# A change to a kernel

A Trainium2 kernel in Tile. Each change is traced through the code before it is run; then its result is given, and at the end why.

## The reference

~~~python
import math
import jax, jax.numpy as jnp
from jax import lax
import numpy as np
D_MODEL = 2048
BATCH = 1
SEQ = 256
DEPTH = 1
N_HEADS = 16
QK_NOPE_DIM = 128
ROPE_DIM = 64
V_HEAD_DIM = 128
Q_LORA_RANK = 512
KV_LORA_RANK = 512
MLA_WIDTH = N_HEADS * V_HEAD_DIM
CONV_WIDTH = D_MODEL
CONV_K = 3
ROPE_THETA = 10000.0
RMS_EPS = 1e-6
BLOCK_Q = 128
IN_SPLIT = [
    Q_LORA_RANK,
    KV_LORA_RANK,
    ROPE_DIM,
    MLA_WIDTH,
    CONV_WIDTH,
    CONV_WIDTH,
    CONV_WIDTH,
    CONV_WIDTH,
    D_MODEL,
    D_MODEL,
]
IN_TOTAL = sum(IN_SPLIT)
kernel_name = "hybrid_mla_shortconv_gated_merge"
def _rmsnorm(x, g):
    xf = x.astype(jnp.float32)
    r = lax.rsqrt(jnp.mean(xf * xf, axis=-1, keepdims=True) + RMS_EPS)
    return (xf * r * g.astype(jnp.float32)).astype(x.dtype)
def _rope_tables(positions):
    inv_freq = ROPE_THETA ** (-jnp.arange(0, ROPE_DIM, 2, dtype=jnp.float32) / ROPE_DIM)
    ang = positions.astype(jnp.float32)[..., None] * inv_freq
    return jnp.cos(ang), jnp.sin(ang)
def _apply_rope(x, cos, sin):
    xf = x.astype(jnp.float32)
    x1, x2 = jnp.split(xf, 2, axis=-1)
    out = jnp.concatenate([x1 * cos - x2 * sin, x1 * sin + x2 * cos], axis=-1)
    return out.astype(x.dtype)
def _causal_mla_attention(q_nope, q_rope, k_nope, k_rope, v):
    b, s, h, _ = q_nope.shape
    nb = s // BLOCK_Q
    scale = 1.0 / math.sqrt(QK_NOPE_DIM + ROPE_DIM)
    qn_blocks = q_nope.reshape(b, nb, BLOCK_Q, h, QK_NOPE_DIM).transpose(1, 0, 2, 3, 4)
    qr_blocks = q_rope.reshape(b, nb, BLOCK_Q, h, ROPE_DIM).transpose(1, 0, 2, 3, 4)
    key_pos = jnp.arange(s, dtype=jnp.int32)
    def one_block(args):
        qn, qr, blk = args
        sc = (jnp.einsum('bqhd,bkhd->bhqk', qn, k_nope)
              + jnp.einsum('bqhr,bkr->bhqk', qr, k_rope)).astype(jnp.float32) * scale
        q_pos = blk * BLOCK_Q + jnp.arange(BLOCK_Q, dtype=jnp.int32)
        mask = key_pos[None, :] <= q_pos[:, None]
        sc = jnp.where(mask[None, None], sc, -jnp.inf)
        p = jax.nn.softmax(sc, axis=-1).astype(v.dtype)
        return jnp.einsum('bhqk,bkhd->bqhd', p, v)
    out = lax.map(one_block, (qn_blocks, qr_blocks, jnp.arange(nb, dtype=jnp.int32)))
    return out.transpose(1, 0, 2, 3, 4).reshape(b, s, h, V_HEAD_DIM)
def setup_inputs(seed: int = 0) -> dict:
    key = jax.random.key(seed)
    ks = jax.random.split(key, 16)
    f32 = jnp.float32
    def w(k, shape, fan_in):
        return jax.random.normal(k, shape, f32) * (fan_in ** -0.5)
    def gain(k, n):
        return 1.0 + 0.02 * jax.random.normal(k, (n,), f32)
    x = jax.random.normal(ks[0], (BATCH, SEQ, D_MODEL), f32)
    start = jax.random.randint(ks[1], (BATCH, 1), 0, 1024, dtype=jnp.int32)
    positions = start + jnp.arange(SEQ, dtype=jnp.int32)[None, :]
    return {
        "x": x,
        "positions": positions,
        "pre_norm_g": gain(ks[2], D_MODEL),
        "w_in": w(ks[3], (D_MODEL, IN_TOTAL), D_MODEL),
        "q_a_norm_g": gain(ks[4], Q_LORA_RANK),
        "w_q_b": w(ks[5], (Q_LORA_RANK, N_HEADS * (QK_NOPE_DIM + ROPE_DIM)), Q_LORA_RANK),
        "kv_a_norm_g": gain(ks[6], KV_LORA_RANK),
        "w_kv_b": w(ks[7], (KV_LORA_RANK, N_HEADS * (QK_NOPE_DIM + V_HEAD_DIM)), KV_LORA_RANK),
        "conv_w": w(ks[8], (CONV_K, CONV_WIDTH), CONV_K),
        "w_o_mla": w(ks[9], (MLA_WIDTH, D_MODEL), MLA_WIDTH),
        "w_o_conv": w(ks[10], (CONV_WIDTH, D_MODEL), CONV_WIDTH),
        "w_out": w(ks[11], (D_MODEL, D_MODEL), D_MODEL),
        "post_norm_g": gain(ks[12], D_MODEL),
    }
def reference(x, positions, pre_norm_g, w_in, q_a_norm_g, w_q_b, kv_a_norm_g, w_kv_b,
              conv_w, w_o_mla, w_o_conv, w_out, post_norm_g):
    b, s, _ = x.shape
    cos, sin = _rope_tables(positions)
    for _layer in range(DEPTH):
        h = _rmsnorm(x, pre_norm_g)
        proj = jnp.einsum('bsd,de->bse', h, w_in)
        cuts = [int(c) for c in np.cumsum(IN_SPLIT)[:-1]]
        (q_a, c_kv, k_rope, z_mla, c_in, b_gate, c_gate, z_conv,
         g_mla, g_conv) = jnp.split(proj, cuts, axis=-1)
        q = jnp.einsum('bsr,re->bse', _rmsnorm(q_a, q_a_norm_g), w_q_b)
        q = q.reshape(b, s, N_HEADS, QK_NOPE_DIM + ROPE_DIM)
        q_nope, q_rope = q[..., :QK_NOPE_DIM], q[..., QK_NOPE_DIM:]
        kv = jnp.einsum('bsr,re->bse', _rmsnorm(c_kv, kv_a_norm_g), w_kv_b)
        kv = kv.reshape(b, s, N_HEADS, QK_NOPE_DIM + V_HEAD_DIM)
        k_nope, v = kv[..., :QK_NOPE_DIM], kv[..., QK_NOPE_DIM:]
        q_rope = _apply_rope(q_rope, cos[:, :, None, :], sin[:, :, None, :])
        k_rope = _apply_rope(k_rope, cos, sin)
        attn = _causal_mla_attention(q_nope, q_rope, k_nope, k_rope, v)
        attn = attn.reshape(b, s, MLA_WIDTH) * jax.nn.silu(z_mla)
        y_mla = jnp.einsum('bse,ed->bsd', attn, w_o_mla)
        u = c_gate * c_in
        u_pad = jnp.pad(u, ((0, 0), (CONV_K - 1, 0), (0, 0)))
        conv = sum(conv_w[k] * u_pad[:, k:k + s] for k in range(CONV_K))
        y_conv = jnp.einsum('bse,ed->bsd', b_gate * conv * jax.nn.silu(z_conv), w_o_conv)
        merged = jax.nn.sigmoid(g_mla) * y_mla + jax.nn.sigmoid(g_conv) * y_conv
        out = jnp.einsum('bsd,de->bse', merged, w_out)
        x = x + _rmsnorm(out, post_norm_g)
    return x
_drawn_inputs = setup_inputs
def setup_inputs(seed=0):
    import zlib
    import numpy as np
    out = dict(_drawn_inputs(seed))
    spreads = {}
    factors = {'q_a_norm_g': 8.0, 'kv_a_norm_g': 8.0, 'post_norm_g': 4.103}
    for name, (base, spread) in spreads.items():
        noise = np.random.default_rng([zlib.crc32(name.encode()), seed]).standard_normal(out[name].shape)
        drawn = base * np.exp(spread * noise) if base else spread * noise
        out[name] = __import__('jax').numpy.asarray(drawn.astype(out[name].dtype))
    for name, factor in factors.items():
        out[name] = (out[name] * factor).astype(out[name].dtype)
    return out
~~~

## The kernel

This version passes the check below. Parts that the changes do not touch are left out, as marked.

~~~python
import math
from contextlib import ExitStack
import numpy as np
import concourse.bass as bass
import concourse.tile as tile
from concourse import mybir
from concourse._compat import with_exitstack
from concourse.masks import make_causal_mask, make_identity
F32 = mybir.dt.float32
F32R = mybir.dt.float32r
I32 = mybir.dt.int32
AF = mybir.ActivationFunctionType
ALU = mybir.AluOpType
PSUM = bass.MemoryType.PSUM
P = 128
S = 256
NT = S // P
D = 2048
# ... lines 19 to 49 left out
def _parts_exact(bits, n):
# ... lines 51 to 53 left out
    for _ in range(n):
# ... lines 55 to 57 left out
        out.append(float(c))
# ... lines 59 to 65 left out
def tile_layer(ctx: ExitStack, tc: tile.TileContext, xw, w0, xb, x, pos, pvec, post_g, wc, wz, wcv, wkr, wqk, wqr, wv, cwr, wsq, xf, out):
# ... lines 67 to 79 left out
    dram = ctx.enter_context(tc.tile_pool(name="dram", bufs=1, space=bass.MemoryType.DRAM))
    plan = []
    def add(ap, width=UNIT):
        plan.append((ap, width))
# ... lines 84 to 89 left out
    for h in range(H):
        g, second = divmod(h, HG)
        if g + 1 < NG:
            made[h].append(("a" if second else "r", g + 1))
# ... lines 94 to 101 left out
    for i, j in order:
        if i == "z":
            u_gate[j // 4][j % 4] = add(wz[j // 4, j % 4])
        elif i in ("a", "r", "v"):
# ... lines 106 to 112 left out
    out_order = [(c, k) for c in range(2) for k in range(3)] + [(0, 3), (1, 3)]
    out_order += [(c, k) for c in (2, 3) for k in range(4)]
    u_out = {ck: add(wsq[4, ck[0], ck[1]]) for ck in out_order}
    raws, splits, early = {}, {}, {}
    done = {"raw": 0, "split": 0}
    def load_raw(i):
# ... lines 119 to 124 left out
        elif i in (1, 2):
# ... lines 126 to 135 left out
    def split_unit(i):
        t, w = raws.pop(i), plan[i][1]
        parts = []
        if i == u_kr:
            t = t[:, :w].rearrange("p (k c) -> p k c", k=KD)
            for h in range(2):
# ... lines 142 to 145 left out
                parts.append(both.rearrange("p k j c -> p k (j c)"))
# ... lines 147 to 157 left out
        for h in range(0, w, HALF):
            n = min(HALF, w - h)
            if u_out[3, 0] <= i < u_out[3, 3]:
                both = sraw.tile([P, 2, HALF], F32R, name=f"whl{i}_{h}", tag=SRAW[len(last_parts) % 3], bufs=2)
                last_parts.append(both)
# ... lines 163 to 167 left out
            parts.append((hi, lo))
# ... lines 169 to 179 left out
    def take(i):
        ahead(i)
        return pieces(splits.pop(i))
# ... lines 183 to 251 left out
    lat_f = {n: at_f[:, 4 * i : 4 * i + 4, :].rearrange("p (t k) s -> p t (k s)", t=NT) for i, n in enumerate(("qa", "ckv"))}
# ... lines 253 to 255 left out
    for i, area in enumerate((cv_f[:, :n, :], cv_f[:, n : 2 * n, :], at_f[:, H - n :, :])):
        early[u_qa[3 + i]] = area.rearrange("p k s -> p (k s)")
# ... lines 258 to 262 left out
    def turned(src, via, n, far=None, queue=nc.gpsimd):
# ... lines 264 to 266 left out
        if far is None:
            far = dram.tile([P, P * n], F32, name="far", tag=f"far{n}", bufs=4)[:, :]
# ... lines 269 to 280 left out
    def split_scaled(dst, src, k):
        if k < 3:
            a = nc.vector.tensor_scalar(dst[:, k, :S], src, col("pre_g", k), None, op0=ALU.mult)
# ... lines 284 to 286 left out
        tc.keep_in_program_order(
            nc.vector.scalar_tensor_tensor(
                dst[:, k, S:], src, col("pre_g", k), dst[:, k, :S].bitcast(F32), op0=ALU.mult, op1=ALU.subtract
            )
        )
    def squares(name, chunks):
        ss = temp(f"ss_{name}", (P, NT), tag="rms_s")
        for t, (src, junk) in enumerate(chunks):
# ... lines 295 to 302 left out
    def input_norm():
        ss = squares("x", [(x_tok[:, t, :], x_tok[:, t, :]) for t in range(NT)])
        v = temp("v_x", (P, NT), tag="rms_v")
        nc.vector.tensor_scalar(v[:, :], ss[:, :], 1.0 / D, EPS, op0=ALU.mult, op1=ALU.add)
        inverse_root(r_col[:, :], v[:, :])
        nc.vector.tensor_tensor(r_sq[:, :], r_col[:, :], r_col[:, :], op=ALU.mult)
# ... lines 309 to 311 left out
        far = dram.tile([NT, S // NT], F32, name="far_r")
# ... lines 313 to 324 left out
    def rows(dst):
        tc.keep_in_program_order(nc.vector.tensor_tensor(dst, dst, r_x[:, :], op=ALU.mult))
    tables_pi = temp("ta_i", (P, SQ), I32, 1)
    def tables():
# ... lines 329 to 335 left out
        scale(r[:, :], y[:, :], col("freq"), None, op0=ALU.mult)
        def less(r, n, c):
            scale(y[:, :], n[:, :], c, None, op0=ALU.mult)
# ... lines 339 to 341 left out
        scale(y[:, :], r[:, :], inv, None, op0=ALU.mult)
# ... lines 343 to 347 left out
        scale(n1[:, :], r[:, :], inv, small, op0=ALU.mult, op1=ALU.add)
# ... lines 349 to 351 left out
        yield
        lim = float(np.nextafter(np.float32(math.pi), np.float32(0)))
        tc.keep_in_program_order(nc.vector.tensor_scalar(r[:, :], r[:, :], lim, -lim, op0=ALU.min, op1=ALU.max))
        nc.vector.scalar_tensor_tensor(y[:, :], r[:, :], -1.0, r[:, :], op0=ALU.mult, op1=ALU.max)
        tc.keep_in_program_order(nc.scalar.activation(n2[:, :], r[:, :], AF.Sin))
        tc.keep_in_program_order(nc.scalar.activation(n1[:, :], y[:, :], AF.Sin, bias=hpi[:, :], scale=-1.0))
        yield
# ... lines 359 to 361 left out
        for dst, src in ((cos_t, n1), (sin_t, n2)):
# ... lines 363 to 366 left out
            else:
                tc.keep_in_program_order(
                    nc.gpsimd.tensor_scalar(dst[32:64, :], dst[quarter, :], -1.0, None, op0=ALU.mult)
                )
            copied(dst[64:, :], dst[half, :])
        yield
    def rope(src, dst, keep=False):
        a, b = temp("rp_a", bufs=1), temp("rp_b", bufs=1)
        first = nc.vector.tensor_tensor(a[:, :], src, cos_t[:, :], op=ALU.mult)
        if keep:
            tc.keep_in_program_order(first)
        for q in range(4):
            i, o = slice(32 * q, 32 * q + 32), slice(32 * (q ^ 1), 32 * (q ^ 1) + 32)
            nc.vector.tensor_tensor(b[o, :], src[i, :], sin_t[i, :], op=ALU.mult)
        nc.vector.tensor_tensor(dst, a[:, :], b[:, :], op=ALU.add)
    def latent_products(pss, k, w, wk):
        cols = [x_both[:, k, o : o + P] for o in (0, P, S, S + P)]
        wh, wl_ = w(wk, R)
        for i, ws, first, last in ((0, wh, True, False), (2, wh, False, False), (0, wl_, False, True)):
            for t in range(NT):
                matmul(
                    pss[t][:, :], cols[i + t], ws, start=first and k == 0, stop=last and k == KD - 1
                )
    def latent_norm(name, pss, then=None):
        f = lat_f[name]
        ss = squares(name, [(pss[t][:, :], f[:, t, :]) for t in range(NT)])
        v, r = temp(f"v_{name}", (P, NT), tag="rms_v"), temp(f"r_{name}", (P, NT), tag="rms_r")
        nc.vector.scalar_tensor_tensor(v[:, :], ss[:, :], 1.0 / R, r_sq[:, :], op0=ALU.mult, op1=ALU.mult)
# ... lines 395 to 398 left out
        nc.vector.tensor_tensor(r[:, :], r[:, :], r_col[:, :], op=ALU.mult)
        far = dram.tile([P, NT * R], F32, name=f"far_{name}")
        for t in range(NT):
            nc.scalar.activation(f[:, t, :], pss[t][:, :], AF.Copy, scale=r[:, t : t + 1])
# ... lines 403 to 407 left out
    def latent_split(name, both, g):
        f = lat_f[name].rearrange("p t (i k x) -> p k t i x", i=4, k=KR)
        for k in range(KR):
            hi, lo = (both[:, k, o : o + S].rearrange("p (t i x) -> p t i x", t=NT, i=4) for o in (0, S))
            tc.keep_in_program_order(nc.scalar.activation(hi, f[:, k], AF.Copy, scale=col(g, k)))
            tc.keep_in_program_order(
                nc.vector.scalar_tensor_tensor(lo, f[:, k], col(g, k), hi.bitcast(F32), op0=ALU.mult, op1=ALU.subtract)
# ... lines 415 to 417 left out
    for i in range(KD // 2):
# ... lines 419 to 421 left out
        w = take(u_qa[i])
# ... lines 423 to 425 left out
    for i in range(4):
        w = take(u_ckv[i])
# ... lines 428 to 454 left out
    def narrow(names, w, j, src, **kw):
        pss = [bank(n, **kw) for n in names]
        blocks = [
            (ps, w((j + i) * KR + k, P), src[:, k, :], k == 0, k == KR - 1)
            for i, ps in enumerate(pss) for k in range(KR)
        ]
        first_parts(blocks)
        def rest():
            second_parts(blocks)
            for ps in pss:
                f = temp("f")
                whole(f[:, :], ps)
                yield f
        return rest
    def group_a(g, together=False):
        w = take(u_grp["a", g])
# ... lines 471 to 473 left out
        yield
# ... lines 475 to 479 left out
        for j, f in enumerate(fs):
            split_act(qn[0][:, j, :], qn[1][:, j, :], f[:, :])
        for j, f in enumerate((k or keys())()):
            split_act(kn[:, 0, j, :], kn[:, 1, j, :], f[:, :])
        groups["a", g] = qn, kn
    def group_r(g):
        kw = {} if g else {"tag": "cv", "bufs": 2}
        rest = narrow([f"qr{g}"], take(u_grp["r", g]), 0, qa, **kw)
        yield
# ... lines 489 to 495 left out
    def group_v(v):
        vv = pair("vv", (P, NT, HV * DV))
        w = take(u_grp["v", v])
# ... lines 499 to 505 left out
        yield
# ... lines 507 to 527 left out
    def softmax(h, sc, wide_sc, behind):
# ... lines 529 to 545 left out
        nc.vector.tensor_scalar(nb[:, :], mx[:, :], -SCALE, None, op0=ALU.mult)
# ... lines 547 to 553 left out
        for t in range(NT):
            o = slice(t * P, (2 * t + 1) * P)
            nc.vector.tensor_scalar(p[:, o], p[:, o], rs[:, t : t + 1], None, op0=ALU.mult)
# ... lines 557 to 564 left out
    def values(h, pt):
# ... lines 566 to 572 left out
        yield
# ... lines 574 to 579 left out
        nc.vector.tensor_tensor(at, f[:, :].rearrange("p (t i x) -> p t i x", t=NT, i=4), at, op=ALU.mult)
        if j == HV - 1:
            g = h // HV
            tc.keep_in_program_order(
                nc.gpsimd.dma_start(out=far_at[g][:, :], in_=at_f[:, 4 * g : 4 * g + 4, :].rearrange("p k s -> p (k s)"))
            )
    at_t = at_f[:, :, :].rearrange("p (v t k) s -> p v t (k s)", v=NV, t=NT)
    far_at, far_cv, far_m = (
        [dram.tile([P, NT * 512], F32, name=f"far_{n}{g}") for g in range(4)] for n in ("at", "cv", "m")
    )
    z_ps = {}
    def quarter(pss, w, i):
        for t in range(NT):
            for k4 in range(4):
                k = 4 * i + k4
                a = [x_both[:, k, o + t * P : o + (t + 1) * P] for o in (0, S)]
                product(pss[t][:, :], a, w(k4, 512), k == 0, k == KD - 1)
    def gates(v, i):
        if i == 0:
            z_ps["now"] = [bank(f"z{v}_{t}") for t in range(NT)]
        quarter(z_ps["now"], take(u_gate[v][i]), i)
    def gates_done(v):
        for t in range(NT):
            ps, g, r = z_ps["now"][t], at_t[:, v, t, :], r_col[:, t : t + 1]
            nc.scalar.activation(g, ps[:, :], AF.Sigmoid, scale=r)
            now = nc.vector.scalar_tensor_tensor(g, ps[:, :], r, g, op0=ALU.mult, op1=ALU.mult)
# ... lines 606 to 614 left out
    def channels(h, i):
        if i == 0:
            cv_ps["now"] = [bank(f"cv{h}_{t}", tag="cv", bufs=2) for t in range(NT)]
        quarter(cv_ps["now"], take(u_head[h][i]), i)
        if i == 3:
            channels_done(*divmod(h, 4))
    def channels_done(j, n):
        for t in range(NT):
# ... lines 623 to 625 left out
                nc.scalar.activation(u, ps[:, :], AF.Copy, scale=r)
            elif n == 1:
                nc.vector.scalar_tensor_tensor(u, ps[:, :], r, u, op0=ALU.mult, op1=ALU.mult)
            elif n == 2:
                nc.scalar.activation(w, ps[:, :], AF.Copy, scale=r)
            else:
                g = temp("cg", (P, 512), bufs=1)
                nc.scalar.activation(g[:, :], ps[:, :], AF.Sigmoid, scale=r)
                nc.vector.scalar_tensor_tensor(g[:, :], ps[:, :], r, g[:, :], op0=ALU.mult, op1=ALU.mult)
                nc.vector.tensor_tensor(w, w, g[:, :], op=ALU.mult)
    def channels_join(j, t):
        u, w = cv_t[:, j, t, :], cv_w[:, t, :]
        nc.vector.tensor_tensor(u, u, w, op=ALU.mult)
        via = temp("cw", (P, 512), bufs=2) if t else temp("mv2", (P, 512), bufs=1, tag="mv2x")
        go, _ = turned(u, via, 4, far_cv[j][:, 512 * t : 512 * (t + 1)])
        go()
        return lambda: None
    def taps(j, t):
        u, parts = cv_t[:, j, t, :], []
        def bring(dst, src):
            tc.keep_in_program_order(nc.gpsimd.dma_start(out=dst, in_=src))
        for d in (1, 2):
            m = temp(f"mv{d}", (P, 512), bufs=1, tag=f"mv{d}x")
            if t:
                bring(m[:d, :], cv_t[P - d :, j, 0, :])
            else:
                tc.keep_in_program_order(nc.gpsimd.memset(m[:d, :], 0.0))
            bring(m[d:, :], u[: P - d, :])
            parts.append(m[:, :])
        def tap(d):
            cw = temp("cw", (P, 512), bufs=2)
            bring(cw[:, :], cwr[2 - d : 3 - d, 512 * j : 512 * (j + 1)].to_broadcast([P, 512]))
            return cw
        def join(dst, a, b, op):
            tc.keep_in_program_order(nc.vector.tensor_tensor(dst, a, b, op=op))
        cws = [tap(d) for d in (1, 2)]
        yield
        for a, cw in zip(parts, cws):
            join(a, a, cw[:, :], ALU.mult)
        join(parts[0], parts[0], parts[1], ALU.add)
        cw = tap(0)
        yield
        join(u, u, cw[:, :], ALU.mult)
        join(u, u, parts[0], ALU.add)
        yield
# ... lines 671 to 683 stand in the diff
                    x = area[:, i, k, :]
                    nc.vector.scalar_tensor_tensor(
                        x, x, col("pre_g", KH * i + kq * c + k), r_x[:, :], op0=ALU.mult, op1=ALU.mult
                    )
                yield
            a11, a21 = area[:, 0, :, :P], area[:, 0, :, P:]
            a12, a22 = area[:, 1, :, :P], area[:, 1, :, P:]
            u, w, f7, f3 = (
                cv_f[:, 8 + 2 * i : 10 + 2 * i, :].rearrange("p a (b s) -> p (a b) s", b=2) for i in range(4)
            )
            def tt(o, a, b, op):
                nc.vector.tensor_tensor(o, a, b, op=op)
            def part(n, src, sign=1.0):
                f = early_pool.tile([P, kq, 2, P], F32R, name=f"form{n}_{c}", tag="form", bufs=2)
                hi, lo = f[:, :, 0, :], f[:, :, 1, :]
                nc.scalar.activation(hi, src, AF.Copy, scale=sign)
                if sign == 1.0:
                    nc.vector.tensor_tensor(lo, src, hi.bitcast(F32), op=ALU.subtract)
                else:
                    nc.vector.scalar_tensor_tensor(lo, src, sign, hi.bitcast(F32), op0=ALU.mult, op1=ALU.subtract)
# ... lines 704 to 710 stand in the diff
            for n, src, sign, s in (
                ("11", a11, 1.0, None), ("22", a22, 1.0, None), ("12", a12, 1.0, None), ("5", u, 1.0, (u, a22, a21, ALU.subtract)),
                ("6", w, -1.0, (w, u, a11, ALU.add)), ("7", f7, 1.0, (f7, a11, a21, ALU.subtract)),
                ("3", f3, 1.0, (f3, w, a12, ALU.subtract)),
            ):
                if s:
                    tt(*s)
                go = part(n, src, sign)
                yield
                go()
        while True:
            yield
    form_steps = make_forms()
    tap, coming, ps_by_head = None, [], {}
    def arrive():
        coming.pop(0)()
    def score(h, later=False):
        made_here = scores(h)
        def rest():
            ps_by_head[h], come = made_here(later)
            coming.append(come)
        return rest if later else rest()
    for h in range(H):
        v, at = divmod(h, HV)
        if at == 0:
            for i in range(4):
                gates(v, i)
                if v == 0 and i == 0:
                    ckv_come()
                elif v == 0 and i == 1:
                    key_rope()
                elif v == 0 and i == 2:
                    latent_split("qa", qa, "q_g")
                elif v and i == 0:
                    arrive()
                elif v and i == 1:
                    pt = turn(ps_by_head.pop(h - 1))
                    next(tap)
                elif v and i == 2:
                    o = values(h - 1, pt)
                    next(o)
                    finish_all(make("v", v))
                    score(h)
                    finish_all(o)
            if v:
                next(tap)
            else:
                latent_split("ckv", ckv, "kv_g")
            gates_done(v)
            if v:
                arrive()
        if h == 0:
            ahead(u_grp["r", 0])
            for i in first:
                finish_all(make(*i))
        if at == 2:
            score(h)
        channels(h, 0)
        if h == 0:
            score(h)
        if at in (1, 3) and h < H - 1:
            arrive()
        if at == 0:
            coming.append(gates_turn(v, 0))
        channels(h, 1)
        if at == 0:
            arrive()
            coming.append(gates_turn(v, 1))
        else:
            pt = turn(ps_by_head.pop(h - 1))
        if h == H - 2:
            score(h + 1)
        if at == 2 or h == H - 1:
            next(tap)
        if at == 2:
            arrive()
# ... lines 787 to 793 stand in the diff
        steps = [make(*i, *([at == 3] if i[0] == "a" else [])) for i in made[h]]
        if at:
            steps.append(values(h - 1, pt))
        for g in steps:
            next(g)
        if not at:
            arrive()
            if v:
                coming.append(channels_join(v - 1, 0))
        ahead_by_one = at in (0, 2) and h < H - 2
        if ahead_by_one:
            rest = score(h + 1, later=True)
        finish_all(*steps[::-1])
        if h == H - 1:
            pt = turn(ps_by_head.pop(h))
        channels(h, 3)
        if ahead_by_one:
            rest()
        if at == 2 or h == H - 1:
            next(tap)
        while len(coming) > ahead_by_one and h < H - 1:
            arrive()
        if h == H - 1:
            finish_all(values(h, pt))
        if at == 3:
            coming.append(channels_join(v, 1))
        if at == 1:
            tap = taps(v, 1)
            next(tap)
        elif at == 3 and h + 1 < H or h == H - 2:
            tap = taps(v, 0)
            next(tap)
    coming.append(channels_join(3, 0))
    while coming:
        arrive()
    bstack.close()
    fstack.close()
    estack.close()
    right = ctx.enter_context(ExitStack())
    wides = right.enter_context(tc.tile_pool(name="wides", bufs=1, side="right", reuse_waits="tile"))
    sraw = right.enter_context(tc.tile_pool(name="sraw", bufs=1, side="right", reuse_waits="tile"))
    gstack = ExitStack()
    forms = gstack.enter_context(tc.tile_pool(name="forms", bufs=1, side="right", reuse_waits="tile"))
    SRAW = ("rt", "rb", "rc")
    last_parts = []
    def sum_tile(name, tag):
        return sraw.tile([P, UNIT], F32, name=name, tag=tag, bufs=2)
    def wide(name, tag, bufs=1):
        return wides.tile([P, 512], F32, name=name, tag=tag, bufs=bufs)
    kept = {}
    def keep(key, t):
        kept[key] = dram.tile([P, 512], F32, name="kept_" + "_".join(map(str, key)))
        queue = nc.gpsimd if key[0] == "m" else nc.scalar
        tc.keep_in_program_order(queue.dma_start(out=kept[key][:, :], in_=t[:, :]))
# ... lines 848 to 855 stand in the diff
    def plain(i, pss, both, kk, after=None):
        def load():
            if done["raw"] <= i:
                load_raw(i)
                done["raw"] += 1
        def split():
            if done["split"] <= i:
                split_unit(i)
                done["split"] += 1
            return pieces(splits.pop(i))
        def mm(w):
            if kk == 0:
                pss.extend(bank(f"sq{i}_{t}") for t in range(NT))
            for t in range(NT):
                for k4 in range(4):
                    a = [both(4 * kk + k4)[:, o + t * P : o + (t + 1) * P] for o in (0, S)]
                    product(pss[t][:, :], a, w(k4, 512), kk == 0 and k4 == 0, kk == 3 and k4 == 3)
        unit(load, split, mm, after)
    def block(c, n, both, afters, last):
        pss = []
        out = []
        for kk in range(4):
            plain(u_d[c][n][kk], pss, both, kk, (lambda: last(pss)) if kk == 3 else afters.get(kk))
            out.append(seq.pop())
        return out
    def turned_unit(far, both, first, queue=nc.sync):
        box = []
        def load():
            t = wpool.tile([P, UNIT], F32, name=f"turned{len(seq)}_{first}", tag="raw", bufs=3)
            for i, f in enumerate(far):
                queue.dma_start(out=t[:, i * 1024 : (i + 1) * 1024], in_=f[:, :])
            box.append(t)
        def split():
            for i in range(len(far)):
                for t in range(NT):
                    o = i * 1024 + t * 512
                    split_turned(box[0][:, o : o + 512], both[first + i], t)
        return [load, split, None, None]
    def split_turned(src, both, t):
        ts, lo = slice(t * P, (t + 1) * P), slice(t * P + S, (t + 1) * P + S)
        split_act(quarters(both[:, :, ts]), quarters(both[:, :, lo]), by_rows(src, 4))
    def gate_block(c, n, key, afters):
        def last(pss):
            for t in range(NT):
                g = wide(f"sg{n}_{c}_{t}", "abcd"[2 * n + t])
                nc.scalar.activation(g[:, :], pss[t][:, :], AF.Sigmoid, scale=r_col[:, t : t + 1])
                keep((key, c, t), g)
            if 3 in afters:
                afters[3]()
        return block(c, n, lambda k: x_both[:, k, :], afters, last)
    def branch_block(c, both):
        y = []
        def early():
            for t in range(NT):
                y.append(wide(f"y{c}_{t}", "y", 2))
                again(("gm", c, t), y[t])
        def last(pss):
            if c == 3:
                for t in range(NT):
                    y.append(wide(f"y{c}_{t}", "y", 2))
                    nc.scalar.activation(y[t][:, :], pss[t][:, :], AF.Copy)
                    keep(("y", c, t), y[t])
                return
            early()
            for t in range(NT):
# ... lines 921 to 926 stand in the diff
            g, m = (
                wide(f"v{n}{c}_{t}", "y", 2) if c < 2 else late.tile([P, 512], F32, name=f"v{n}{c}_{t}")
                for n in "gm"
# ... lines 930 to 948 stand in the diff
                go()
        return block(c, 3, lambda k: both[k // 4][:, k % 4, :], {1: soon}, last)
    def paired(c):
        banks, raw, res = {}, {}, {}
        def load(n, k, tag):
            def go():
                t = sum_tile(f"b{c}_{n}_{k}", tag)
                nc.sync.dma_start(out=t[:, :], in_=wsq[n, c, k])
                raw[n, k] = t
            return go
        def split(name, src, plus):
            def go():
                t = raw[src]
                if plus and name[:2] != "V7":
                    nc.vector.tensor_tensor(t[:, :], t[:, :], raw[plus][:, :], op=ALU.add)
                if name[:2] == "V5":
                    k = plus[1]
                    tc.keep_in_program_order(
                        nc.gpsimd.dma_start(out=raw[1, k][:, :], in_=wsq[1, c, 2 + k], accum_op=ALU.add)
                    )
                out = []
                for h in range(2):
                    hi = wpool.tile([P, HALF], F32R, name=f"shi{c}_{name}_{h}", tag="whi", bufs=5)
                    lo = wpool.tile([P, HALF], F32R, name=f"slo{c}_{name}_{h}", tag="wlo", bufs=5)
                    split_act(hi[:, :], lo[:, :], t[:, h * HALF : (h + 1) * HALF])
                    out.append((hi, lo))
                return pieces(out)
            return go
        def mm(b, f, u, first, last):
            tag, bufs = {"X": ("cv", 2), "Z": ("st", 1), "Y": ("o", 1)}[b]
            def go(w):
                if first and u == 0:
                    banks[b] = bank(f"s{b}{c}", tag=tag, bufs=bufs)
                for k4 in range(4):
                    k = 4 * u + k4
                    a = (form[f][:, k, 0, :], form[f][:, k, 1, :])
                    more = {} if first else {"skip_group_check": True}
                    product(banks[b][:, :], a, w(k4, 512), first and k == 0, k == KH - 1, **more)
            return go
        def copy(name, b):
            res[name] = wide(f"s{name}{c}", name)
            nc.scalar.activation(res[name][:, :], banks[b][:, :], AF.Copy)
        def plus(name, b):
            nc.vector.tensor_tensor(res[name][:, :], res[name][:, :], banks[b][:, :], op=ALU.add)
        def gate(name, key, t, sign, src=None):
# ... lines 994 to 1004 left out
            plus("b", "Z")
            gate("b", "gc", 0, -1.0)
        def done_y():
            plus("a", "Y")
            gate("a", "gm", 0, 1.0)
        items = [
            ("Q1", (0, 0), "rt", None, "11", "X", True, False, lambda: copy("a", "X")),
            ("V5", (0, 0), None, (1, 0), "5", "Z", True, False, None),
            ("V6", (0, 0), None, (1, 2), "6", "X", False, False, lambda: copy("b", "X")),
            ("V7", (1, 0), None, (1, 2), "7", "X", False, False, done_c),
            ("V4", (0, 0), None, (0, 2), "22", "X", False, True, done_x),
            ("V3", (1, 2), None, None, "3", "Z", False, True, done_z),
            ("Q2", (0, 2), None, None, "12", "Y", True, True, done_y),
        ]
        loads = {"Q1": ((0, 0), "rt"), "V5": ((1, 0), "rb"), "V6": ((1, 2), "rc"), "V4": ((0, 2), "rb")}
        out = {}
        for name, (n, k), _, p, f, b, first, last, after in items:
            us = []
            for u in range(2):
                ld = None
                if name in loads:
                    (ln, lk), tag = loads[name]
                    ld = load(ln, lk + u, tag)
                us.append([
                    ld, split(f"{name}{u}", (n, k + u), p and (p[0], p[1] + u)), mm(b, f, u, first, last),
                    after if u else None,
                ])
            out[name] = us
        return out
    def interleave(s, after):
        for name in ("Q1", "V5", "V6", "V7", "V4", "V3", "Q2"):
            seq.extend(s[name])
            seq.extend(after.get(name, []))
    bothp = {}
    def both_tiles(n):
        if not bothp:
            xstack.close()
            bothp["pool"] = main.enter_context(tc.tile_pool(name="bothp", bufs=1, reuse_waits="tile"))
        return [bothp["pool"].tile([P, 4, 2 * S], F32R, name=f"{n}_both{i}", tag=f"both{i}", bufs=1) for i in range(4)]
    class Late(list):
        def __init__(self, n):
            self.n = n
        def __getitem__(self, i):
            if not len(self):
                self.extend(both_tiles(self.n))
            return list.__getitem__(self, i)
# ... lines 1051 to 1058 stand in the diff
    s1, s2, s3 = (paired(c) for c in (1, 2, 3))
# ... lines 1060 to 1075 stand in the diff
    def merged_tiles():
        gstack.close()
        nonlocal late
        m_pool["pool"] = right.enter_context(tc.tile_pool(name="merged_pool", bufs=1, side="right", reuse_waits="tile"))
        late = lstack.enter_context(tc.tile_pool(name="late", bufs=1, side="right", reuse_waits="tile"))
        m_b.extend(m_pool["pool"].tile([P, 4, 2 * S], F32R, name=f"m_both{i}") for i in range(4))
    def m_unit(c):
        u = turned_unit(far_m[c : c + 1], m_b, c, nc.gpsimd)
        def after(v):
            old = v[3]
            v[3] = lambda: (old and old(), u[0]())
        return after, u[1]
    b2, b3 = v[2:]
    old_last = s3["Q2"][1][3]
    s3["Q2"][1][3] = lambda: (old_last(), merged_tiles())
    for c, (v, at) in enumerate(((v[1][0], v[1][2]), (b2[0], b2[2]), (b3[0], b3[3]))):
        load_after, m_split = m_unit(c)
        load_after(v)
        old = at[3]
        at[3] = lambda old=old, m_split=m_split: (m_split(), old and old())
    seq.extend(b2 + b3)
    nl = ns = 0
    ready = {}
    for j in range(len(seq)):
        ahead_loads = 0
        while nl < len(seq):
            if nl > j and seq[nl][0]:
                pass
            if sum(1 for q in seq[j + 1 : nl + 1] if q[0]) > 4:
                break
            if seq[nl][0]:
                seq[nl][0]()
            nl += 1
        if nl == len(seq):
            left = sum(1 for q in seq[j + 1 :] if q[0])
            while left + done["raw"] - u_out[0, 0] < 3:
                load_raw(done["raw"])
                done["raw"] += 1
        while ns < min(j + 3, len(seq)):
            ready[ns] = seq[ns][1]()
            ns += 1
        if j + 3 > len(seq) and done["split"] == u_out[0, 0]:
            split_unit(done["split"])
            done["split"] += 1
        w = ready.pop(j)
        if seq[j][2]:
            seq[j][2](w)
        if seq[j][3]:
            seq[j][3]()
    last_m = turned_unit(far_m[3:4], m_b, 3, nc.gpsimd)
    def out_product(ps, t, w, kk):
        ts = slice(t * P, (t + 1) * P)
        for k4 in range(4):
            k = 4 * kk + k4
            m = m_b[kk]
            product(ps[:, :], (m[:, k4, ts], m[:, k4, t * P + S : (t + 1) * P + S]), w(k4, 512), k == 0, k == KD - 1)
    def out_products(pss, w, kk):
        for t in range(NT):
            out_product(pss[t], t, w, kk)
    pss = [[bank(f"out{c}_{t}") for t in range(NT)] for c in range(2)]
    for i, (c, kk) in enumerate(out_order[:3]):
# ... lines 1137 to 1144 stand in the diff
    op = ctx.enter_context(tc.tile_pool(name="op", bufs=1))
    xr = op.tile([P, NT, D], F32, name="xr")
    og = op.tile([P, NT, D], F32, name="og")
    gb = op.tile([P, D], F32, name="gb")
    nc.scalar.dma_start(out=gb[:, :], in_=post_g.to_broadcast([P, D]))
    nc.scalar.dma_start(out=xr[:, :, :], in_=x)
    def out_block(c, t, ps):
        cs = slice(512 * c, 512 * c + 512)
        junk = op.tile([P, 512], F32, name=f"junk{c}_{t}", tag="junk", bufs=2)
        nc.scalar.activation(junk[:, :], ps[:, :], AF.Square, accum_out=ssq[:, t, c : c + 1])
        if c == 3 and t:
            return ps
        og_now = nc.vector.tensor_tensor(og[:, t, cs], ps[:, :], gb[:, cs], op=ALU.mult)
        if c == 3:
            tc.keep_in_program_order(og_now)
    last = []
    def row_norm(t):
        ss, rr = row_s[t], row_r[t]
        nc.scalar.activation(ss[:, :], ssq[:, t, 3:4], AF.Sqrt, scale=1.0 / D, bias=part[:, t : t + 1])
        tc.keep_in_program_order(nc.vector.reciprocal(rr[:, :], ss[:, :]))
        return rr
    def normed(t, a, b, rr):
        cs = slice(a, b)
        r = nc.vector.scalar_tensor_tensor(
            og[:, t, cs], og[:, t, cs], rr[:, 0:1], xr[:, t, cs], op0=ALU.mult, op1=ALU.add
        )
        tc.keep_in_program_order(r)
    def store(t, a, b, src):
        tc.keep_in_program_order(nc.sync.dma_start(out=out[t * P : (t + 1) * P, a:b], in_=src))
    def finish(t):
        rr = row_norm(t)
        for a, b in ((0, 256), (256, 512), (512, 1024), (1024, 1536), (1536, 2048)):
            normed(t, a, b, rr)
            store(t, a, b, og[:, t, a:b])
    def finish_by_two(t, ps):
        fins = [bank(f"fin{i}", tag=tag, bufs=1)[:, :S] for i, tag in enumerate(("st", "o"))]
        cuts = [(512 + S * i, 512 + S * (i + 1)) for i in range(2)]
        for fin, (a, b) in zip(fins, cuts):
            matmul(fin, ident[:, :], xr[:, t, a:b], start=True, stop=False)
        rr = row_norm(t)
        dg = op.tile([P, P], F32, name="dg")
        tc.keep_in_program_order(nc.scalar.activation(dg[:, :], ident[:, :], AF.Copy, scale=rr[:, 0:1]))
        o = op.tile([P, 512], F32, name="o_fin")
        for i, (fin, (a, b)) in enumerate(zip(fins, cuts)):
            matmul(fin, dg[:, :], og[:, t, a:b], start=False, stop=True)
            tc.keep_in_program_order(nc.scalar.activation(o[:, S * i : S * (i + 1)], fin, AF.Copy))
        for a, b in ((0, 256), (256, 512), (1024, 1536)):
            normed(t, a, b, rr)
            store(t, a, b, og[:, t, a:b])
        cs = slice(1536, 2048)
        tc.keep_in_program_order(nc.vector.tensor_tensor(og[:, t, cs], ps[:, :], gb[:, cs], op=ALU.mult))
# ... lines 1196 to 1203 stand in the diff
        for kk in range(4) if c == 2 else (3,):
            out_products(pss[c], take(u_out[c, kk]), kk)
        for t in range(NT):
            out_block(c, t, pss[c][t])
    nc.vector.reduce_sum(part[:, :], ssq[:, :, :3], axis=mybir.AxisListType.X)
    nc.vector.tensor_scalar(part[:, :], part[:, :], 1.0 / D, EPS, op0=ALU.mult, op1=ALU.add)
    pss = [bank(f"out3_{t}") for t in range(NT)]
    for t in range(NT):
        for kk in range(4):
            if t == 0:
                last.append(take(u_out[3, kk]))
            out_product(pss[t], t, last[kk], kk)
        ps = out_block(3, t, pss[t])
        finish_by_two(t, ps) if t else finish(t)
def _cols(w):
    k, n = w.shape
    return np.ascontiguousarray(
        w.reshape(k // P, P, n // P, P).transpose(2, 1, 0, 3)
    ).reshape(n // P, P, k)
def _feat(v):
    return v.reshape(-1, P).T
def kernel(x, positions, pre_norm_g, w_in, q_a_norm_g, w_q_b, kv_a_norm_g, w_kv_b,
           conv_w, w_o_mla, w_o_conv, w_out, post_norm_g):
    import concourse.bacc as bacc
    from concourse.bass_utils import run_bass_kernel_spmd
    arr = lambda a: np.asarray(a)
    x, w_in, w_q_b, w_kv_b = arr(x), arr(w_in), arr(w_q_b), arr(w_kv_b)
    conv_w, w_o_mla, w_o_conv, w_out = arr(conv_w), arr(w_o_mla), arr(w_o_conv), arr(w_out)
    x2 = x.reshape(S, D)
    sizes = [R, R, DR, D, D, D, D, D, D, D]
    cuts = np.cumsum([0] + sizes)
    q_a, c_kv, k_r, z, c_in, b_g, c_g, z_c, g_m, g_c = (
        w_in[:, a:b] for a, b in zip(cuts[:-1], cuts[1:])
    )
    wq = w_q_b.reshape(R, H, DN + DR)
    wkv = w_kv_b.reshape(R, H, DN + DV)
    def grouped(w):
        w = _cols(np.ascontiguousarray(w).reshape(R, -1)).reshape(NG, -1, P, R)
        return np.ascontiguousarray(w.transpose(0, 2, 1, 3)).reshape(NG, P, -1)
    wv = np.ascontiguousarray(wkv[:, :, DN:]).reshape(KR, P, NV, HV * DV)
    wv = np.ascontiguousarray(wv.transpose(2, 1, 0, 3)).reshape(NV, P, -1)
    wqk = np.concatenate([grouped(wq[:, :, :DN]), grouped(wkv[:, :, :DN])], axis=2)
    freq = (10000.0 ** (-np.arange(0, DR, 2) / DR)).astype(np.float32)
    pv = np.zeros((P, PV_N), np.float32)
    cols = {
        "pre_g": _feat(arr(pre_norm_g)), "q_g": _feat(arr(q_a_norm_g)), "kv_g": _feat(arr(kv_a_norm_g)),
# ... lines 1250 to 1255 left out
    arrays = {
# ... lines 1257 to 1278 left out
        "xf": xt.reshape(2, KD // 2, P, S).transpose(0, 2, 1, 3).reshape(2, P, UNIT),
# ... lines 1280 to 1282 left out
    for name, a in arrays.items():
        ins[f"{name}_dram"] = a
        args.append(
            nc.dram_tensor(f"{name}_dram", a.shape, mybir.dt.from_np(a.dtype), kind="ExternalInput").ap()
        )
    args.append(nc.dram_tensor("out_dram", (S, D), F32, kind="ExternalOutput").ap())
# ... lines 1289 to 1292 left out
~~~

## The check

Each version is built for the chip and then run in the instruction-level simulator with its race detector on. The run must end, and the outputs must be finite and agree with the reference within bounds. A version can fail by a data race, a semaphore race, a deadlock, NaN or inf, wrong values, a read of memory that it has not written, or a refusal by the build. The simulator fills memory that was never written with NaN and refuses most reads of bytes that still belong to an earlier tile. Tile gives a tile its slot at its first write; tiles of one tag take their slots in the order in which the code first writes them, while other ready work may be reordered; a deadlock over slots is found when the kernel is built.

## Change 1, to the kernel above

~~~diff
--- before.py
+++ after.py
@@ -671,13 +671,17 @@
     cv_w = bp.tile([P, NT, 512], F32, name="cv_w")
     KH = KD // 2
     FORMS = ("11", "5", "6", "7", "22", "3", "12")
-    far_form = {n: dram.tile([P, KH * 2 * P], F32R, name=f"far_form{n}") for n in FORMS}
+    far_form = {n: dram.tile([P, KH * 2 * P], F32, name=f"far_form{n}") for n in FORMS}
     def make_forms():
         kq = KH // 2
         for c in range(2):
             area = at_f[:, 8:, :].rearrange("p (i k) s -> p i k s", i=2)
             for i in range(2):
-                nc.sync.dma_start(out=area[:, i], in_=xf[i][:, c * kq * S : (c + 1) * kq * S].rearrange("p (k s) -> p k s", k=kq))
+                tc.keep_in_program_order(
+                    nc.sync.dma_start(out=area[:, i], in_=xf[i][:, c * kq * S : (c + 1) * kq * S].rearrange("p (k s) -> p k s", k=kq))
+                )
+            yield
+            yield
             yield
             for i in range(2):
                 for k in range(kq):
@@ -704,7 +708,7 @@
                 w = kq * 2 * P
                 return lambda: tc.keep_in_program_order(
                     nc.gpsimd.dma_start(
-                        out=far_form[n][:, c * w : (c + 1) * w], in_=f[:, :, :, :].rearrange("p k j c -> p (k j c)")
+                        out=far_form[n][:, c * w : (c + 1) * w], in_=f[:, :, :, :].rearrange("p k j c -> p (k j c)").bitcast(F32)
                     )
                 )
             goes = []
@@ -787,7 +791,7 @@
         if 0 < h < 8:
             next(form_steps)
         channels(h, 2)
-        if 0 < h < 8:
+        if h < 8:
             next(form_steps)
         if 0 < h < 8:
             next(form_steps)
@@ -848,8 +852,10 @@
     def again(key, t):
         tc.keep_in_program_order(nc.gpsimd.dma_start(out=t[:, :], in_=kept[key][:, :]))
     form = {n: forms.tile([P, KH, 2, P], F32R, name=f"form_{n}") for n in FORMS}
-    for n in FORMS:
-        nc.gpsimd.dma_start(out=form[n][:, :, :, :].rearrange("p k j c -> p (k j c)"), in_=far_form[n][:, :])
+    def bring_form(n):
+        nc.sync.dma_start(
+            out=form[n][:, :, :, :].rearrange("p k j c -> p (k j c)").bitcast(F32), in_=far_form[n][:, :]
+        )
     seq = []
     def unit(load=None, split=None, mm=None, after=None):
         seq.append([load, split, mm, after])
@@ -921,6 +927,7 @@
                 nc.vector.tensor_tensor(y[t][:, :], pss[t][:, :], y[t][:, :], op=ALU.mult)
                 keep(("m", c, t), y[t])
         return block(c, 2, lambda k: both[k // 4][:, k % 4, :], {}, last)
+    fetches = []
     def merged_block(c, both):
         got = []
         def fetch(t):
@@ -930,19 +937,26 @@
             )
             again(("gc", c, t), g)
             again(("y" if c == 3 else "m", c, t), m)
+            q = None
             if c == 3:
                 q = late.tile([P, 512], F32, name=f"vq{t}")
                 again(("gm", c, t), q)
-                nc.vector.tensor_tensor(m[:, :], m[:, :], q[:, :], op=ALU.mult)
-            got.append((g, m))
+            got.append((g, m, q))
         def soon():
-            for t in range(1 if c < 2 else NT):
-                fetch(t)
+            if c < 2:
+                fetch(0)
+            elif c == 2:
+                for f in fetches[2:]:
+                    for t in range(NT):
+                        f(t)
+        fetches.append(fetch)
         def last(pss):
             for t in range(NT):
                 if len(got) <= t:
                     fetch(t)
-                g, m = got[t]
+                g, m, q = got[t]
+                if q:
+                    nc.vector.tensor_tensor(m[:, :], m[:, :], q[:, :], op=ALU.mult)
                 nc.vector.tensor_tensor(g[:, :], pss[t][:, :], g[:, :], op=ALU.mult)
                 nc.vector.tensor_tensor(m[:, :], m[:, :], g[:, :], op=ALU.add)
                 go, _ = turned(m[:, :], g[:, :], 4, far_m[c][:, 512 * t : 512 * (t + 1)])
@@ -1051,8 +1065,8 @@
     make_identity(nc, ident[:, :])
     seq.extend(gate_block(0, 0, "gm", {}))
     at_b, cv_b = Late("at"), Late("cv")
-    at_u = [turned_unit(far_at[2 * i : 2 * i + 2], at_b, 2 * i) for i in range(2)]
-    cv_u = [turned_unit(far_cv[2 * i : 2 * i + 2], cv_b, 2 * i) for i in range(2)]
+    at_u = [turned_unit(far_at[i : i + 1], at_b, i) for i in range(4)]
+    cv_u = [turned_unit(far_cv[i : i + 1], cv_b, i) for i in range(4)]
     g0 = gate_block(0, 1, "gc", {})
     p = [branch_block(c, at_b) for c in range(4)]
     v = [merged_block(c, cv_b) for c in range(4)]
@@ -1060,16 +1074,25 @@
     gate_last, branch_last = s2["Q2"][1][3], p[2][3][3]
     p[2][3][3] = None
     s2["Q2"][1][3] = lambda: (gate_last(), branch_last())
+    seq.extend(g0)
+    def with_form(u, n):
+        old = u[0]
+        u[0] = lambda: (old(), bring_form(n))
+    with_form(seq[4], "11")
+    with_form(seq[6], "5")
+    for name, n in (("Q1", "6"), ("V5", "7"), ("V6", "22"), ("V4", "3")):
+        with_form(s1[name][1], n)
+    with_form(p[1][0], "12")
     interleave(s1, {
-        "Q1": g0[:1], "V5": g0[1:2], "V6": g0[2:3], "V7": g0[3:] + at_u[:1], "V4": at_u[1:] + p[0][:2],
-        "V3": p[0][2:], "Q2": p[1][:3],
+        "Q1": at_u[:1] + p[0][:1], "V5": at_u[1:2] + p[0][1:2], "V6": at_u[2:3] + p[0][2:3], "V7": at_u[3:] + p[0][3:],
+        "V4": p[1][:2], "V3": p[1][2:3], "Q2": p[1][3:],
     })
     interleave(s2, {
-        "Q1": p[1][3:], "V5": p[2][:1], "V6": p[2][1:2], "V7": p[2][2:3], "V4": p[2][3:], "Q2": p[3][:1],
+        "Q1": p[2][:1], "V5": p[2][1:2], "V6": p[2][2:3], "V7": p[2][3:], "V4": p[3][:2], "Q2": p[3][2:3],
     })
     interleave(s3, {
-        "Q1": p[3][1:2], "V5": p[3][2:3], "V6": p[3][3:] + cv_u[:1], "V7": cv_u[1:] + v[0][:1], "V4": v[0][1:3],
-        "V3": v[0][3:], "Q2": v[1],
+        "Q1": p[3][3:] + cv_u[:1], "V5": cv_u[1:2] + v[0][:1], "V6": cv_u[2:3] + v[0][1:2], "V7": cv_u[3:] + v[0][2:3],
+        "V4": v[0][3:] + v[1][:1], "V3": v[1][1:2], "Q2": v[1][2:],
     })
     m_b = Late("m")
     m_pool, late, lstack = {}, None, ExitStack()
@@ -1137,8 +1160,6 @@
         w = take(u_out[c, kk])
         if i == 0:
             last_m[0]()
-        if i == 2:
-            last_m[1]()
         out_products(pss[c], w, kk)
     lstack.close()
     main.close()
@@ -1196,8 +1217,11 @@
         store(t, 512, 1024, o[:, :])
         normed(t, 1536, 2048, rr)
         store(t, 1536, 2048, og[:, t, cs])
-    for c, kk in out_order[3:6]:
-        out_products(pss[c], take(u_out[c, kk]), kk)
+    for i, (c, kk) in enumerate(out_order[3:6]):
+        w = take(u_out[c, kk])
+        if i == 1:
+            last_m[1]()
+        out_products(pss[c], w, kk)
     for c in range(3):
         if c == 2:
             pss.append([bank(f"out{c}_{t}") for t in range(NT)])
~~~

### Trace

1. The hunks in order.
- H1: the DRAM tiles `far_form` go from F32R to F32.
- H2: the `xf` loads into `area` (`at_f[:, 8:, :]`) are kept in program order; two more `yield`s follow.
- H3: the GpSimd store of a `form` tile is bitcast to F32.
- H4: the middle `next(form_steps)` also runs at h = 0.
- H5: the seven GpSimd loads of `form[n]` become `bring_form`, on `nc.sync`, destination bitcast to F32.
- H6, H7: `fetches` list; the c = 3 product `m * q` moves into `last`; the fetches of c = 2 and 3 both run in the `soon` of c = 2.
- H8: `at_u`, `cv_u` become four units each, tag "raw", bufs 3.
- H9: `g0` goes first in `seq`; `with_form` attaches form loads; new interleave.
- H10, H11: `last_m[1]()` moves behind `lstack.close()` and `main.close()`.

2. Generator count (H2, H4). Per c before: 1 + 2 + 7 = 10 yields, 20 in all, against 7 × 3 = 21 calls, the 21st running the last `go()`. Now 12 per c, 24 in all, so the final `go()` (form "3", c = 1) needs call 25. The hunk gives 1 + 21 = 22 calls.
This reading needs testing against the placement of the `yield` after the scaling. It stands at 16 spaces, the depth of `for k`, so inside `for i`: two per c, as counted. The old count of 21 matches the 21 calls exactly, which supports it.

3. Other callers of `form_steps`? The printed h loop has none apart from lines 787 to 793, and the printed code after it, up to `bstack.close()`, has none. With 22 calls: calls 1 to 3 are the yields after the load of c = 0; 4 and 5 scale; 6 to 12 build forms "11", "22", "12", "5", "6", "7", "3". Call 13 runs `go()` of "3" for c = 0 and loads c = 1; 14 and 15 are empty; 16 and 17 scale; 18 builds "11"; 19 stores "11" and builds "22"; 20 stores "22", builds "12"; 21 stores "12", builds "5"; 22 stores "5", builds "6". The generator then stays suspended.
So `far_form["6"]`, `["7"]` and `["3"]` never have the columns `c * w : (c + 1) * w` for c = 1 written. With KH = 8, kq = 4, w = 1024, these are columns 1024 to 2047.

4. Does the hunk hide a further call? Old lines 787 to 793 are: `if 0 < h < 8:`, `next`, `channels(h, 2)`, `if`, `next`, `if`, `next`. That is seven lines and the whole gap. The printed text resumes with `steps = [make(...)`. Old lines 704 to 710 end with `goes = []`, followed at once by the `for n, src, sign, s` loop. The window is h = 1 to 7 for two calls and h = 0 to 7 for one: 7 + 8 + 7 = 22. The shortfall of three calls stands.

5. Who reads those bytes? `bring_form` reads `in_=far_form[n][:, :]`, all 2048 columns. Order of calls: "11" on `seq[4]` (`g0[0]`, as gate block (0, 0) fills 0 to 3), "5" on `seq[6]`, then "6" on `s1["Q1"][1]`, "7" on V5, "22" on V6, "3" on V4, "12" on `p[1][0]`. Each wrapped unit has a load function: Q1, V5, V6 and V4 are in `loads`, so `old()` is callable. The load for "6" reads DRAM columns 1024 to 2047 that no instruction wrote. The matmuls of V6 with u = 1 then take `form["6"][:, k, ...]` for k = 4 to 7, which map to exactly those columns, into bank X, and `copy("b", "X")` carries it to the "gc" gate. Unwritten memory holds NaN; the access itself is a read of never-written bytes.

6. Writes into `area` at h = 0 (H4). The load overwrites `at_f[:, 8:, :]` after `channels(0, 2)`. `early[u_qa[5]]` uses `at_f[:, H - n :, :]`, consumed in the latent phase before the h loop. `lat_f` uses rows 0 to 7 only. The gates of v = 2 write rows 8 to 11 at h = 8, after call 22 at h = 7. The temporaries `cv_f[:, 8:16]` belong to j = 2 and 3, first written at h = 8. No overlap arises from the earlier start.

7. Legality of H1, H3, H5. The Trainium skill, "DMA: Bandwidth & Descriptors", states that a float32r destination always casts and that casting is for GpSimd only. The bitcast makes the sync load F32 to F32, a plain copy. The store has an F32 view on both sides. Whether the builder objects to an F32R matmul operand written through an F32 view, the Trainium skill does not say; no refusal is derived.

8. Form loads against readers. Loads run up to four loading units ahead of `mm`. "11" is traced by index 4, Q1 starts at 8. "6" rides on index 9, V6 starts at 16. "3" rides on V4's second unit, ahead of V3. "12" rides on `p[1][0]`, right after V4 and before Q2. Each write is traced before its reader.

9. `Late("at")` closes `xstack` at the first `at_u` split. `at_u[0]` is index 10, split at j = 8 since `ns < j + 3`. The last reader of `x_both` is `g0[3]` at index 7, already traced. `at_u[i]` precedes `p[0][i]`, which reads `both[k // 4]` with k // 4 = kk = i. `cv_u[0]` follows `p[3][3]` directly, so its split is traced at j two before, while `p[3][1:]` still reads tags `both1` to `both3`; it takes `both0`, last read by `p[3][0]` much earlier. `cv_u[1]` is three places after `p[3][3]`. The slots free in order.

10. H7. `soon` of c = 2 runs at `b2[1]`, after `merged_tiles()`, so `late` exists. `fetches[2:]` holds c = 2 and 3, each appending to its own `got`. `kept` entries "gc" and "gm" for c = 3 come from s3, "y" from `p[3][3]`, all earlier. Tile names are distinct, ten tiles as before.

11. H10, H11. `out_order[3:6]` is (1, 0), (1, 1), (1, 2); `m_b[3]` is first read at kk = 3, after the split at i = 1. The split reads a `wpool` "raw" tile after `main.close()`; whether `wpool` belongs to `main` is in lines left out, though `take` still works there. `take` calls between the load and the split allocate more "raw" tiles against three slots; `ahead` is left out, so a slot cycle cannot be established.

12. Weighing. The missing c = 1 halves of `far_form` "6", "7" and "3" follow from the call count on every schedule. A slot deadlock in step 11 or a refusal in step 7 would come earlier, at the build, but neither follows from printed lines. The first bad event is the sync load of `far_form["6"]`, ahead of any NaN reaching a matmul. If the simulator lets that DMA copy the fill pattern, the failure would show as NaN instead. The forecast is a read of never-written memory.

Verdict before the run: it reads memory that it has not written, or goes out of bounds (chance of passing: 7 in 100).

### Result

The version produced NaN or inf.

~~~text
NonfiniteError: far_form6_642 has 131072 nan elements, 50%
~~~

## Trying a fix

Steps 2 to 5 found this: `make_forms` needs 25 calls and gets 22. The 131072 nan elements are 128 partitions times columns 1024 to 2047 of `far_form["6"]`, its unwritten c = 1 half. A repair must supply three more calls before h = 8 rewrites `area`.

~~~diff
--- before.py
+++ after.py
@@ -796,4 +796,6 @@
         if 0 < h < 8:
             next(form_steps)
+        if 4 < h < 8:
+            next(form_steps)
         steps = [make(*i, *([at == 3] if i[0] == "a" else [])) for i in made[h]]
         if at:
~~~

One further call at h = 5, 6 and 7 gives 22 + 3 = 25, so the last `go()` stores form "3" at h = 7, before rows 8 to 11 of `at_f` are rewritten. Both longer waits and the early start at h = 0 stay. Each form is still stored before the next is built. The build got through the new interleave once, so the slot risk is small; a race or wrong value that the NaN hid remains possible. Chance of passing: 84 in 100.

The patched version passed the check.

The run confirms the count: with 22 + 3 = 25 calls no NaN is left, and the check passes; on a chip the patched version was not run. The patch cures the fault and takes back no line of the change: both added `yield` lines and the early step at h = 0 stay. It gives up only some spreading, since h = 5, 6 and 7 each take one more step. The sentence before the patch, that a repair must supply three more calls, is too strict. Dropping one added `yield` per c leaves 22 yields, so that one more call, the 23rd, would be enough.

## Why change 1 failed

The rule comes from the code: each `go()` stands behind its `yield`, so the calls must number at least one more than the yields for the last store to be traced. Before the change 20 yields met exactly 21 calls, with none to spare.

A chip would be harmed too: V6, V7 and V3 would multiply leftover DRAM bytes (not run).

The trace in hindsight. Steps 2 to 5 decided it. Step 12 expected a read of never-written memory; the message reports it as NaN in `far_form6`, the source of that load.

Step 9 has two false statements. "`p[3][1:]` still reads tags `both1` to `both3`": only `p[3][3]`, reading `both3`, is still to come. "`cv_u[1]` is three places after `p[3][3]`": it is four, with `cv_u[0]` and two V5 units between.

Step 1 is wrong in a detail: `g0` does not go first in `seq`, since the four units of `gate_block(0, 0, "gm", {})` stand before it, as step 5 has it.

Steps 6, 10 and 11 rested on left-out lines (`early`, `cv_t`, the body of `gate`, `wpool`, `ahead`). The doubts of steps 7 and 11 are settled for the build and the check: the patched version keeps the bitcast loads and the moved `last_m[1]()` and passed. No second fault showed.

To carry over. When a change adds a `yield` to a generator that a fixed loop steps with `next`, recount yields against calls, including the extra call for work behind the last `yield`. Then list the stores that are never traced and who reads those bytes.
